# A change to a kernel

A Trainium2 kernel in Tile. Each change is traced through the code before it is run; then its result is given, and at the end why.

## The inputs

From the reference program:

~~~python
D_MODEL = 1024
BATCH = 1
SEQ = 2048
DEPTH = 1
HEAD_DIM = D_MODEL // 16
ATTN_HEADS = 6
ATTN_WIDTH = ATTN_HEADS * HEAD_DIM
ATTN_PATTERNS = ((128, 1), (512, 4), (2048, 16))
HEADS_PER_PATTERN = ATTN_HEADS // len(ATTN_PATTERNS)
CONV_GROUPS = 4
CONV_WIDTH = CONV_GROUPS * HEAD_DIM
CONV_TAPS = 31
LRU_HEADS = 6
LRU_WIDTH = LRU_HEADS * HEAD_DIM
LRU_CONV_TAPS = 4
LRU_C = 8.0
MIX_WIDTH = ATTN_WIDTH + CONV_WIDTH + LRU_WIDTH
D_FF = 4 * D_MODEL
RMS_EPS = 1e-6
LN_EPS = 1e-5
Q0 = 0
K0 = Q0 + ATTN_WIDTH
V0 = K0 + ATTN_WIDTH
CA0 = V0 + ATTN_WIDTH
CG0 = CA0 + CONV_WIDTH
LG0 = CG0 + CONV_WIDTH
LX0 = LG0 + LRU_WIDTH
IN_COLS = LX0 + LRU_WIDTH
kernel_name = "hymba_style_conv_dilattn_rglru_block"
_drawn_inputs = setup_inputs
def setup_inputs(seed: int = 0) -> dict:
    key = jax.random.key(seed)
    ks = jax.random.split(key, 20)
    n = jax.random.normal
    f32 = jnp.float32
    x = n(ks[0], (BATCH, SEQ, D_MODEL), f32)
    norm1_g = 1.0 + 0.02 * n(ks[1], (DEPTH, D_MODEL), f32)
    w_in = n(ks[2], (DEPTH, D_MODEL, IN_COLS), f32) * D_MODEL ** -0.5
    conv_dw_w = n(ks[3], (DEPTH, CONV_TAPS, CONV_WIDTH), f32) * CONV_TAPS ** -0.5
    conv_dw_b = 0.02 * n(ks[4], (DEPTH, CONV_WIDTH), f32)
    conv_ln_g = 1.0 + 0.02 * n(ks[5], (DEPTH, CONV_WIDTH), f32)
    conv_ln_b = 0.02 * n(ks[6], (DEPTH, CONV_WIDTH), f32)
    lru_conv_w = n(ks[7], (DEPTH, LRU_CONV_TAPS, LRU_WIDTH), f32) * LRU_CONV_TAPS ** -0.5
    lru_conv_b = 0.02 * n(ks[8], (DEPTH, LRU_WIDTH), f32)
    blk = LRU_WIDTH // LRU_HEADS
    lru_wa = n(ks[9], (DEPTH, LRU_HEADS, blk, blk), f32) * blk ** -0.5
    lru_ba = 0.02 * n(ks[10], (DEPTH, LRU_WIDTH), f32)
    lru_wx = n(ks[11], (DEPTH, LRU_HEADS, blk, blk), f32) * blk ** -0.5
    lru_bx = 0.02 * n(ks[12], (DEPTH, LRU_WIDTH), f32)
    a_c = jax.random.uniform(ks[13], (DEPTH, LRU_WIDTH), f32, 0.9, 0.999)
    a0 = a_c ** (1.0 / LRU_C)
    lru_lambda = jnp.log(a0) - jnp.log1p(-a0)
    w_out = n(ks[14], (DEPTH, MIX_WIDTH, D_MODEL), f32) * MIX_WIDTH ** -0.5
    norm2_g = 1.0 + 0.02 * n(ks[15], (DEPTH, D_MODEL), f32)
    w_up = n(ks[16], (DEPTH, D_MODEL, D_FF), f32) * D_MODEL ** -0.5
    w_down = n(ks[17], (DEPTH, D_FF, D_MODEL), f32) * D_FF ** -0.5
    final_g = 1.0 + 0.02 * n(ks[18], (D_MODEL,), f32)
    return {"x": x, "norm1_g": norm1_g, "w_in": w_in, "conv_dw_w": conv_dw_w, "conv_dw_b": conv_dw_b,
            "conv_ln_g": conv_ln_g, "conv_ln_b": conv_ln_b, "lru_conv_w": lru_conv_w, "lru_conv_b": lru_conv_b,
            "lru_wa": lru_wa, "lru_ba": lru_ba, "lru_wx": lru_wx, "lru_bx": lru_bx, "lru_lambda": lru_lambda,
            "w_out": w_out, "norm2_g": norm2_g, "w_up": w_up, "w_down": w_down, "final_g": final_g}
def setup_inputs(seed=0):
    import zlib
    import numpy as np
    out = dict(_drawn_inputs(seed))
    spreads = {}
    factors = {'norm1_g': 5.126,
     'conv_dw_b': 31.836,
     'conv_ln_g': 59.464,
     'conv_ln_b': 64.0,
     'lru_ba': 21.866,
     'lru_bx': 43.41,
     'norm2_g': 10.456,
     'final_g': 25.334,
     'lru_conv_b': 5.156}
    for name, (base, spread) in spreads.items():
        noise = np.random.default_rng([zlib.crc32(name.encode()), seed]).standard_normal(out[name].shape)
        drawn = base * np.exp(spread * noise) if base else spread * noise
        out[name] = __import__('jax').numpy.asarray(drawn.astype(out[name].dtype))
    for name, factor in factors.items():
        out[name] = (out[name] * factor).astype(out[name].dtype)
    return out
~~~

## The kernel

This version passes the check below.

~~~python
import numpy as np
import concourse.bass as bass
import concourse.tile as tile
from concourse import mybir
F32 = mybir.dt.float32
F32R = mybir.dt.float32r
AF = mybir.ActivationFunctionType
OP = mybir.AluOpType
PSUM = bass.MemoryType.PSUM
P = 128
D = 1024
S = 2048
HS = 1024
NB = 512
KT = D // P
F = 4096
HD = 64
CH = 4
TCKW = {"schedule_with_timeline_sim": False}
NCHUNK = F // P // CH
RMS_EPS = 1e-6
LN_EPS = 1e-5
TAPS = 31
LTAPS = 4
PATTERNS = ((128, 1), (512, 4), (2048, 16))
MASK = -1.0e30
LOW = -10_000_000
Q_T, K_T, V_T, CA_T, CG_T, LG_T, LX_T = 0, 3, 6, 9, 11, 13, 16
MIX_ORDER = [3, 4, 5, 6, 7, 0, 1, 2]
COLUMN_ORDER = [11, 9, 12, 10, 0, 3, 6, 1, 4, 7, 2, 5, 8, 16, 13, 17, 14, 18, 15]
VEC = {}
_n = 0
for _name, _w in (("norm1_g", KT), ("norm2_g", KT), ("final_g", KT), ("conv_dw_w", 2 * TAPS), ("conv_dw_b", 2),
                  ("conv_ln_g", 2), ("conv_ln_b", 2), ("lru_conv_w", 3 * LTAPS), ("lru_conv_b", 3),
                  ("lru_ba", 3), ("lru_bx", 3), ("lru_lambda", 3)):
    VEC[_name] = (_n, _w)
    _n += _w
VEC_N = _n
CONST_N = 6 * 256 + P
def shape_constants():
    c = np.zeros((P, CONST_N), np.float32)
    slopes = (2.0 ** (-8.0 * np.arange(1, 7) / 6)).astype(np.float32)
    i = np.arange(P)[:, None]
    j = np.arange(P)[None, :]
    for g, (window, dil) in enumerate(PATTERNS):
        if g < 2:
            prev, prev_ok = i + P - j, (i + P - j) <= window // dil
            own, own_ok = i - j, (i - j) >= 0
        else:
            same = (i // 64) == (j // 64)
            prev, prev_ok = 64 + (i % 64) - (j % 64), same
            own, own_ok = (i % 64) - (j % 64), same & ((i % 64) >= (j % 64))
        for h in range(2):
            s = slopes[2 * g + h]
            for n, (dist, ok) in enumerate(((prev, prev_ok), (own, own_ok))):
                bias = -s * (dil * dist).astype(np.float32)
                at = (2 * g + h) * 256 + n * P
                c[:, at:at + P] = np.where(ok, bias, np.float32(MASK))
    c[:, 6 * 256:] = np.eye(P, dtype=np.float32)
    return c
def body(tc, xt, w_in, w_out, w_up, w_down, vecs, lru_wa, lru_wx, consts, out):
    nc = tc.nc
    pools = []
    def pool(name, bufs, space=None):
        kw = {} if space is None else {"space": space}
        cm = tc.tile_pool(name=name, bufs=bufs, **kw)
        p = cm.__enter__()
        pools.append(cm)
        return p
    cst = pool("cst", 1)
    sp_ = pool("slots", 24)
    rp = pool("raw", 5)
    wp = pool("wsplit", 4)
    tp = pool("tmp", 3)
    rrp = pool("rows", 2)
    mp = pool("mix", 11)
    pm = pool("pmain", 4, PSUM)
    px = pool("pattn", 3, PSUM)
    pc = pool("pconv", 1, PSUM)
    head = pool("head", 1)
    def slot():
        return sp_.tile([P, HS], F32R, name="slot", tag="S")
    def acc_tile():
        return accp.tile([P, HS], F32, name="acc", tag="ACC")
    def z_tile():
        return head.tile([P, HS], F32, name="z", tag="Z", bufs=3)
    def wide_tile():
        return head.tile([P, HS + 32], F32, name="wide", tag="W", bufs=5)
    def work(h):
        return wide_tile() if h == 0 else mtile()
    def raw_tile():
        return rp.tile([P, NB], F32, name="raw", tag="RAW")
    def tmp_tile():
        return tp.tile([P, NB], F32, name="tmp", tag="T")
    def row_tile():
        return rrp.tile([P, HS], F32, name="row", tag="RR")
    def mtile():
        return mp.tile([P, 544], F32, name="m", tag="M")
    def main_bank():
        return pm.tile([P, NB], F32, name="mm", tag="mm")
    def mix_bank():
        return px.tile([P, NB], F32, name="mb", tag="mb")
    def conv_bank():
        return pc.tile([P, NB], F32, name="cb", tag="cb")
    def low():
        return tc.high_priority(offset=LOW)
    def first():
        return tc.high_priority()
    zscr = tc.dram_tile([9, P, S], F32, name="zscr")
    uscr = tc.dram_tile([2, P, S + 32], F32, name="uscr")
    lscr = tc.dram_tile([3, P, S + 32], F32, name="lscr")
    gscr = tc.dram_tile([3, P, S], F32, name="gscr")
    oscr = tc.dram_tile([3, P, S], F32, name="oscr")
    rscr = tc.dram_tile([3, 4, S], F32, name="rscr")
    wscr = tc.dram_tile([3, 2, S], F32, name="wscr")
    mscr = tc.dram_tile([8, P, S], F32, name="mscr")
    vec = cst.tile([P, VEC_N], F32, name="vec")
    nc.sync.dma_start(vec, vecs)
    con = cst.tile([P, CONST_N], F32, name="con")
    ident = con[:, 6 * 256:]
    ones_d = cst.tile([P, P], F32, name="ones_d")
    nc.gpsimd.memset(ones_d, 1.0 / D)
    ones_c = cst.tile([P, P], F32, name="ones_c")
    nc.gpsimd.memset(ones_c, 1.0 / 256)
    eps_r = cst.tile([P, 1], F32, name="eps_r")
    nc.gpsimd.memset(eps_r, RMS_EPS)
    eps_l = cst.tile([P, 1], F32, name="eps_l")
    nc.gpsimd.memset(eps_l, LN_EPS)
    wab = cst.tile([P, 6 * P], F32, name="wab")
    splus = cst.tile([P, 16], F32, name="splus")
    stat = [cst.tile([P, 96], F32, name=f"stat{h}") for h in range(2)]
    ncol = [cst.tile([P, 48], F32, name=f"ncol{h}") for h in range(2)]
    def v(name, i=0, n=1):
        at = VEC[name][0] + i
        return vec[:, at:at + n]
    def setup():
        nc.sync.dma_start(con, consts)
        nc.gpsimd.memset(wab, 0.0)
        for m, w in enumerate((lru_wa, lru_wx)):
            for t in range(3):
                for j in range(2):
                    at = (m * 3 + t) * P + j * HD
                    nc.sync.dma_start(wab[j * HD:(j + 1) * HD, at:at + HD], w[2 * t + j])
        zero = cst.tile([P, 32], F32, name="zero")
        nc.gpsimd.memset(zero, 0.0)
        for t in range(2):
            nc.sync.dma_start(uscr[t][:, 0:32], zero)
        for t in range(3):
            nc.sync.dma_start(lscr[t][:, 0:32], zero)
        lam = v("lru_lambda", 0, 3)
        w = [splus[:, 3 * i:3 * i + 3] for i in range(5)]
        nc.scalar.activation(w[0], lam, AF.Abs)
        nc.scalar.activation(w[0], w[0], AF.Exp, scale=-1.0)
        nc.vector.tensor_scalar(w[1], w[0], 2.0, None, op0=OP.add)
        nc.vector.reciprocal(w[1], w[1])
        nc.vector.tensor_tensor(w[0], w[0], w[1], OP.mult)
        nc.vector.tensor_tensor(w[1], w[0], w[0], OP.mult)
        nc.vector.memset(w[2], 1.0 / 19)
        for n in range(17, 0, -2):
            nc.vector.tensor_tensor(w[2], w[2], w[1], OP.mult)
            nc.vector.tensor_scalar(w[2], w[2], 1.0 / n, None, op0=OP.add)
        nc.vector.scalar_tensor_tensor(w[2], w[2], 2.0, w[0], op0=OP.mult, op1=OP.mult)
        nc.vector.tensor_scalar(w[3], lam, -1.0, 0.0, op0=OP.mult, op1=OP.max)
        nc.vector.tensor_add(w[2], w[2], w[3])
        nc.vector.tensor_scalar(w[3], w[2], 8.0, None, op0=OP.mult)
        nc.vector.tensor_scalar(w[4], w[2], -8.0, None, op0=OP.mult)
    def split(raw, h, l, scale=None):
        if scale is None:
            nc.scalar.copy(h, raw)
            nc.vector.tensor_sub(l, raw, h.bitcast(F32))
        else:
            nc.scalar.activation(h, raw, AF.Copy, scale=scale)
            nc.vector.scalar_tensor_tensor(l, raw, scale, h.bitcast(F32), op0=OP.mult, op1=OP.subtract)
    def load_w(src):
        raw = raw_tile()
        nc.sync.dma_start(raw, src)
        h = wp.tile([P, NB], F32R, name="wh", tag="WH")
        l = wp.tile([P, NB], F32R, name="wl", tag="WL")
        split(raw, h, l)
        return h, l
    def products(banks, w, n, a, first_, last_):
        wh, wl = w
        ah, al = a
        sl = slice(n * P, (n + 1) * P)
        for b, bank in enumerate(banks):
            cols = slice(b * NB, (b + 1) * NB)
            nc.tensor.matmul(bank, wh[:, sl], ah[:, cols], start=first_, stop=False)
        for b, bank in enumerate(banks):
            cols = slice(b * NB, (b + 1) * NB)
            nc.tensor.matmul(bank, wh[:, sl], al[:, cols], start=False, stop=False)
        for b, bank in enumerate(banks):
            cols = slice(b * NB, (b + 1) * NB)
            nc.tensor.matmul(bank, wl[:, sl], ah[:, cols], start=False, stop=last_)
    def sum_squares(sq, k, blk, src):
        cols = slice(blk * NB, (blk + 1) * NB)
        if k == 0:
            nc.scalar.activation(sq[:, cols], src, AF.Square)
        else:
            t = tmp_tile()
            nc.scalar.activation(t, src, AF.Square)
            nc.vector.tensor_add(sq[:, cols], sq[:, cols], t)
    def mean_bank(sq, blk, bank):
        nc.tensor.matmul(bank, ones_d, sq[:, blk * NB:(blk + 1) * NB], start=True, stop=True)
        return bank
    def groups(tiles, first_pair, last_pair):
        out_, i = [], 0
        n = len(tiles)
        if first_pair:
            out_.append(tiles[:3])
            i = 3
        stop = n - 2 if last_pair else n
        while i < stop:
            out_.append(tiles[i:i + 1])
            i += 1
        if last_pair:
            out_.append(tiles[stop:])
        return out_
    def project(src, group, acts, nk, evac, hook=None):
        banks = [[main_bank() if i < 2 else mix_bank() for _ in range(2)] for i in range(len(group))]
        w = {}
        for k in range(nk):
            while len(acts) < k + 1:
                acts.more()
            if hook is not None and k == hook[0]:
                hook[1]()
            for i, t in enumerate(group):
                if k % 4 == 0:
                    w[i] = load_w(src(t, k // 4))
                products(banks[i], w[i], k % 4, acts[k], k == 0, k == nk - 1)
            while len(acts) < (min(k + 2, nk) if k < 4 else nk):
                acts.more()
        for i, t in enumerate(group):
            evac(t, banks[i])
    last_x = [None]
    def inproj(h):
        sq = row_tile()
        class Acts(list):
            def more(self):
                k = len(self)
                hh, ll = slot(), slot()
                for blk in range(2):
                    cols = slice(blk * NB, (blk + 1) * NB)
                    raw = raw_tile()
                    dma = nc.sync.dma_start(raw, xt[k][:, h * HS + blk * NB:h * HS + (blk + 1) * NB])
                    if h == 0:
                        last_x[0] = dma
                    split(raw, hh[:, cols], ll[:, cols], v("norm1_g", k))
                    sum_squares(sq, k, blk, raw)
                self.append((hh, ll))
        acts = Acts()
        if h:
            while len(acts) < KT:
                acts.more()
        cols_ = groups(COLUMN_ORDER, h == 0, True)
        r1 = row_tile()
        def norm():
            for blk in range(2):
                cols = slice(blk * NB, (blk + 1) * NB)
                bank = mean_bank(sq, blk, main_bank() if h else (mix_bank, conv_bank)[blk]())
                nc.scalar.activation(r1[:, cols], bank, AF.Sqrt, bias=eps_r)
                nc.vector.reciprocal(r1[:, cols], r1[:, cols])
        gates = {}
        held = []
        tok = slice(h * HS, (h + 1) * HS)
        ptok = slice(32 + h * HS, 32 + (h + 1) * HS)
        def evac(t, banks):
            z = z_tile()
            for b, bank in enumerate(banks):
                cols = slice(b * NB, (b + 1) * NB)
                r = r1[:, cols]
                zc = z[:, cols]
                if t < CA_T:
                    g = t % 3
                    src = bank
                    if g == 1:
                        zc = zc.rearrange("p (r s) -> p s r", r=4)
                        src = bank.rearrange("p (s r) -> p s r", r=4)
                        r = r.rearrange("p (s r) -> p s r", r=4)
                    elif g == 2:
                        zc = z.rearrange("p (r s) -> p s r", r=16)[:, b * 32:(b + 1) * 32, :]
                        src = bank.rearrange("p (s r) -> p s r", r=16)
                        r = r.rearrange("p (s r) -> p s r", r=16)
                    if t < K_T:
                        nc.vector.scalar_tensor_tensor(zc, src, HD ** -0.5, r, op0=OP.mult, op1=OP.mult)
                    else:
                        nc.vector.tensor_mul(zc, src, r)
                else:
                    nc.vector.tensor_mul(zc, bank, r)
                    if CA_T <= t < CG_T:
                        nc.vector.tensor_mul(zc, zc, gates[t - CA_T][:, cols])
            if t < CA_T:
                nc.sync.dma_start(zscr[t][:, tok], z)
            elif t < CG_T:
                nc.sync.dma_start(uscr[t - CA_T][:, ptok], z)
            elif t < LG_T:
                nc.scalar.activation(z, z, AF.Sigmoid)
                gates[t - CG_T] = z
            elif t < LX_T:
                nc.scalar.activation(z, z, AF.Gelu_apprx_tanh)
                nc.sync.dma_start(gscr[t - LG_T][:, tok], z)
            else:
                nc.sync.dma_start(lscr[t - LX_T][:, ptok], z)
        for n, grp in enumerate(cols_):
            src = lambda t, q: w_in[t][:, q * NB:(q + 1) * NB]
            if n == 0 and h == 0:
                project(src, grp, acts, KT, evac, (KT - 2, norm))
            elif n == 0:
                project(src, grp, acts, KT, lambda t, b_: held.append((t, b_)))
                norm()
                for t, b_ in held:
                    evac(t, b_)
            else:
                project(src, grp, acts, KT, evac)
    def conv_mixer(h):
        n = HS if h == 0 else NB
        for t0 in range(h * HS, (h + 1) * HS, n):
            ys = []
            for t in range(2):
                u = work(h)
                nc.sync.dma_start(u[:, :n + 30], uscr[t][:, t0 + 2:t0 + n + 32])
                a = work(h)[:, :n]
                nc.vector.tensor_scalar(a, u[:, 0:n], v("conv_dw_w", t * TAPS), v("conv_dw_b", t), op0=OP.mult, op1=OP.add)
                for k in range(1, TAPS):
                    nc.vector.scalar_tensor_tensor(a, u[:, k:k + n], v("conv_dw_w", t * TAPS + k), a, op0=OP.mult, op1=OP.add)
                ys.append(a)
            for c in range(0, n, NB):
                yc = [a[:, c:c + NB] for a in ys]
                s = work(h)[:, :NB]
                nc.vector.tensor_add(s, yc[0], yc[1])
                bank = conv_bank()
                with first():
                    nc.tensor.matmul(bank, ones_c, s, start=True, stop=True)
                for a in yc:
                    nc.vector.tensor_sub(a, a, bank)
                q0 = work(h)[:, :NB]
                nc.scalar.activation(s, yc[0], AF.Square)
                nc.scalar.activation(q0, yc[1], AF.Square)
                nc.vector.tensor_add(q0, q0, s)
                bank = conv_bank()
                with first():
                    nc.tensor.matmul(bank, ones_c, q0, start=True, stop=True)
                nc.scalar.activation(s, bank, AF.Sqrt, bias=eps_l)
                nc.vector.reciprocal(s, s)
                for t, a in enumerate(yc):
                    nc.vector.tensor_mul(a, a, s)
                    nc.scalar.activation(a, a, AF.Silu, scale=v("conv_ln_g", t), bias=v("conv_ln_b", t))
                    nc.sync.dma_start(mscr[3 + t][:, t0 + c:t0 + c + NB], a)
    state = cst.tile([P, 3], F32, name="state")
    def lru_mixer(h):
        n = HS if h == 0 else NB
        for t0 in range(h * HS, (h + 1) * HS, n):
            for t in range(3):
                x = work(h)
                nc.sync.dma_start(x[:, :n + 3], lscr[t][:, t0 + 29:t0 + n + 32])
                gg = work(h)[:, :n]
                nc.sync.dma_start(gg, gscr[t][:, t0:t0 + n])
                u = work(h)[:, :n]
                nc.vector.tensor_scalar(u, x[:, 0:n], v("lru_conv_w", t * LTAPS), v("lru_conv_b", t), op0=OP.mult, op1=OP.add)
                for k in range(1, LTAPS):
                    nc.vector.scalar_tensor_tensor(u, x[:, k:k + n], v("lru_conv_w", t * LTAPS + k), u, op0=OP.mult, op1=OP.add)
                r, i = work(h)[:, :n], work(h)[:, :n]
                for m, (dst, name) in enumerate(((r, "lru_ba"), (i, "lru_bx"))):
                    for c in range(0, n, NB):
                        bank = conv_bank()
                        with first():
                            nc.tensor.matmul(bank, wab[:, (m * 3 + t) * P:(m * 3 + t + 1) * P], u[:, c:c + NB], start=True, stop=True)
                        nc.scalar.activation(dst[:, c:c + NB], bank, AF.Sigmoid, bias=v(name, t))
                nc.vector.tensor_mul(u, u, i)
                a = work(h)[:, :n]
                nc.scalar.activation(a, r, AF.Exp, scale=splus[:, 12 + t:13 + t])
                nc.scalar.activation(r, r, AF.Tanh, scale=splus[:, 9 + t:10 + t])
                nc.scalar.activation(i, a, AF.Square)
                nc.vector.scalar_tensor_tensor(r, i, 1.0, r, op0=OP.add, op1=OP.mult)
                nc.scalar.activation(r, r, AF.Sqrt)
                nc.vector.tensor_mul(u, u, r)
                init = 0.0 if t0 == 0 else state[:, t:t + 1]
                nc.vector.tensor_tensor_scan(i, a, u, init, OP.mult, OP.add)
                if t0 + n < S:
                    nc.vector.tensor_copy(state[:, t:t + 1], i[:, n - 1:n])
                nc.vector.tensor_mul(gg, gg, i)
                nc.sync.dma_start(mscr[5 + t][:, t0:t0 + n], gg)
    def attn_batch(h, g, bt):
        c0 = h * HS + bt * NB
        q = mtile()[:, :NB]
        nc.sync.dma_start(q, zscr[Q_T + g][:, c0:c0 + NB])
        k = mtile()[:, :NB]
        nc.sync.dma_start(k, zscr[K_T + g][:, c0:c0 + NB])
        vv = mtile()[:, :NB]
        nc.sync.dma_start(vv, zscr[V_T + g][:, c0:c0 + NB])
        back = (P, NB, HS)[g]
        lead = 1 if g == 0 else 4
        has_prev = c0 - back >= 0
        kp = vp = None
        if has_prev:
            kp = mtile()[:, :lead * P]
            nc.sync.dma_start(kp, zscr[K_T + g][:, c0 - back:c0 - back + lead * P])
            vp = mtile()[:, :lead * P]
            nc.sync.dma_start(vp, zscr[V_T + g][:, c0 - back:c0 - back + lead * P])
        def to_tokens(src, n):
            bank = mix_bank()
            with first():
                for u in range(n):
                    nc.tensor.transpose(bank[:, u * P:(u + 1) * P], src[:, u * P:(u + 1) * P], ident)
            dst = mtile()[:, :n * P]
            nc.scalar.copy(dst, bank[:, :n * P])
            return dst
        vt = to_tokens(vv, 4)
        vpt = to_tokens(vp, lead) if has_prev else None
        ob = mix_bank()
        for u in range(4):
            sl = slice(u * P, (u + 1) * P)
            if g == 0:
                prev = (k, vt, slice((u - 1) * P, u * P)) if u else ((kp, vpt, slice(0, P)) if has_prev else None)
            else:
                prev = (kp, vpt, sl) if has_prev else None
            unit = g * 8 + bt * 4 + u
            top = stat[h][:, 4 * unit:4 * unit + 2]
            tot = stat[h][:, 4 * unit + 2:4 * unit + 4]
            neg = ncol[h][:, 2 * unit:2 * unit + 2]
            s = mix_bank()
            sb = mtile()[:, :NB]
            for j in range(2):
                hp = slice(j * HD, (j + 1) * HD)
                lo = 0 if prev else P
                with first():
                    if prev:
                        nc.tensor.matmul(s[:, j * 256:j * 256 + P], q[hp, sl], prev[0][hp, prev[2]], start=True, stop=True)
                    nc.tensor.matmul(s[:, j * 256 + P:j * 256 + 256], q[hp, sl], k[hp, sl], start=True, stop=True)
                at = (2 * g + j) * 256
                nc.vector.tensor_tensor_reduce(
                    sb[:, j * 256 + lo:j * 256 + 256], s[:, j * 256 + lo:j * 256 + 256], con[:, at + lo:at + 256],
                    1.0, -3.0e38, OP.add, OP.max, top[:, j:j + 1])
            nc.vector.tensor_scalar(neg, top, -1.0, None, op0=OP.mult)
            for j in range(2):
                lo = 0 if prev else P
                pj = sb[:, j * 256 + lo:j * 256 + 256]
                nc.scalar.activation(pj, pj, AF.Exp, bias=neg[:, j:j + 1], accum_out=tot[:, j:j + 1])
            pt = mix_bank()
            with first():
                for n in range(4):
                    if n % 2 or prev:
                        nc.tensor.transpose(pt[:, n * P:(n + 1) * P], sb[:, n * P:(n + 1) * P], ident)
            ps = mtile()[:, :NB]
            if prev:
                nc.scalar.copy(ps, pt)
            else:
                for j in range(2):
                    nc.scalar.copy(ps[:, j * 256 + P:j * 256 + 256], pt[:, j * 256 + P:j * 256 + 256])
            for j in range(2):
                hp = slice(j * HD, (j + 1) * HD)
                with first():
                    if prev:
                        pc = slice(prev[2].start + j * HD, prev[2].start + (j + 1) * HD)
                        nc.tensor.matmul(ob[hp, sl], prev[1][:, pc], ps[:, j * 256:j * 256 + P], start=True, stop=False)
                    oc = slice(u * P + j * HD, u * P + (j + 1) * HD)
                    nc.tensor.matmul(ob[hp, sl], vt[:, oc], ps[:, j * 256 + P:j * 256 + 256], start=not prev, stop=True)
        return ob
    def attn_pattern(h, g):
        t0 = h * HS
        if g < 2:
            for bt in range(2):
                ob = attn_batch(h, g, bt)
                o = mtile()[:, :NB]
                if g == 0:
                    nc.scalar.copy(o, ob)
                else:
                    nc.scalar.copy(o.rearrange("p (s r) -> p r s", r=4), ob.rearrange("p (r s) -> p r s", r=4))
                nc.sync.dma_start(oscr[g][:, t0 + bt * NB:t0 + (bt + 1) * NB], o)
        else:
            o = [mtile()[:, :NB] for _ in range(2)]
            for bt in range(2):
                ob = attn_batch(h, g, bt).rearrange("p (r s) -> p r s", r=8)
                for b in range(2):
                    dst = o[b].rearrange("p (s r) -> p r s", r=16)[:, bt * 8:(bt + 1) * 8, :]
                    nc.scalar.copy(dst, ob[:, :, b * 32:(b + 1) * 32])
            for b in range(2):
                nc.sync.dma_start(oscr[g][:, t0 + b * NB:t0 + (b + 1) * NB], o[b])
    def stat_rows(h, g, b):
        bank = mix_bank()
        with first():
            if g < 2:
                for u in range(4):
                    unit = g * 8 + b * 4 + u
                    dst = bank[0:4, u * P:(u + 1) * P] if g == 0 else bank[0:4, u:NB:4]
                    nc.tensor.transpose(dst, stat[h][:, 4 * unit:4 * unit + 4], ident)
            else:
                eye = ident.rearrange("p (j s) -> p j s", j=2)[:, :, b * 32:(b + 1) * 32]
                rows = bank[0:4, :].rearrange("p (s r) -> p r s", r=16)
                for u in range(8):
                    unit = 16 + u
                    nc.tensor.matmul(rows[:, 2 * u:2 * u + 2, :], stat[h][:, 4 * unit:4 * unit + 4], eye, start=True, stop=True)
        row = mtile()
        nc.scalar.copy(row[0:4, :NB], bank[0:4, :])
        nc.sync.dma_start(rscr[g][:, h * HS + b * NB:h * HS + (b + 1) * NB], row[0:4, :NB])
    def combine(h):
        t0 = h * HS
        for g in range(3):
            for b in range(2):
                stat_rows(h, g, b)
        ml = mtile()
        m = ml[:, 0:48].rearrange("p (g w) -> p g w", g=3)
        l = ml[:, 48:96].rearrange("p (g w) -> p g w", g=3)
        top, tot = ml[:, 96:112], ml[:, 112:128]
        for g in range(3):
            for dst, k in ((m, 0), (l, 2)):
                for j in range(2):
                    nc.sync.dma_start(dst[j * HD:(j + 1) * HD, g, :],
                                      rscr[g][k + j, t0:t0 + HS].rearrange("(c w) -> c w", w=16))
        def wide(a):
            return a.unsqueeze(1).to_broadcast([P, 3, 16])
        nc.vector.tensor_max(top, m[:, 0, :], m[:, 1, :])
        nc.vector.tensor_max(top, top, m[:, 2, :])
        nc.vector.tensor_tensor(m, m, wide(top), OP.subtract)
        nc.scalar.activation(m, m, AF.Exp)
        nc.vector.tensor_tensor(l, l, m, OP.mult)
        nc.vector.tensor_add(tot, l[:, 0, :], l[:, 1, :])
        nc.vector.tensor_add(tot, tot, l[:, 2, :])
        nc.vector.reciprocal(tot, tot)
        nc.vector.tensor_tensor(m, m, wide(tot), OP.mult)
        for g in range(3):
            for j in range(2):
                nc.sync.dma_start(wscr[g][j, t0:t0 + HS].rearrange("(c w) -> c w", w=16), m[j * HD:(j + 1) * HD, g, :])
        for b in range(2):
            c = slice(t0 + b * NB, t0 + (b + 1) * NB)
            for g in range(3):
                w = mtile()[:, :NB]
                for j in range(2):
                    nc.sync.dma_start(w[j * HD:(j + 1) * HD, :], wscr[g][j:j + 1, c].to_broadcast([HD, NB]))
                o = mtile()[:, :NB]
                nc.sync.dma_start(o, oscr[g][:, c])
                nc.vector.tensor_mul(o, o, w)
                nc.sync.dma_start(mscr[g][:, c], o)
    def mixers(h):
        with low():
            conv_mixer(h)
            for g in range(3):
                attn_pattern(h, g)
            lru_mixer(h)
            combine(h)
    def outproj(h, hook=None):
        acts = []
        for k in MIX_ORDER:
            hh, ll = slot(), slot()
            for blk in range(2):
                cols = slice(blk * NB, (blk + 1) * NB)
                raw = raw_tile()
                nc.sync.dma_start(raw, mscr[k][:, h * HS + blk * NB:h * HS + (blk + 1) * NB])
                split(raw, hh[:, cols], ll[:, cols])
            acts.append((hh, ll))
        sq = row_tile()
        x1 = [None] * KT
        order = []
        def evac(d, banks):
            x1[d] = acc_tile()
            for b, bank in enumerate(banks):
                cols = slice(b * NB, (b + 1) * NB)
                raw = raw_tile()
                nc.sync.dma_start(raw, xt[d][:, h * HS + b * NB:h * HS + (b + 1) * NB])
                nc.vector.tensor_add(x1[d][:, cols], bank, raw)
                sum_squares(sq, len(order), b, x1[d][:, cols])
            order.append(d)
        xs = [None] * KT
        def split_x1(d):
            hh, ll = slot(), slot()
            for b in range(2):
                cols = slice(b * NB, (b + 1) * NB)
                split(x1[d][:, cols], hh[:, cols], ll[:, cols], v("norm2_g", d))
            xs[d] = (hh, ll)
        for n, grp in enumerate(groups(list(range(KT)), False, True)):
            project(lambda t, q: w_out[t][:, q * NB:(q + 1) * NB], grp, acts, KT, evac, (4, hook) if n == 0 and hook else None)
            if grp[-1] < 4:
                split_x1(grp[-1])
        for d in range(4, KT):
            split_x1(d)
        return x1, xs, sq
    def mlp(h, x1, xs, sq):
        ms = row_tile()
        def rescale():
            for b in range(2):
                cols = slice(b * NB, (b + 1) * NB)
                bank = mean_bank(sq, b, main_bank())
                nc.scalar.activation(ms[:, cols], bank, AF.Identity, bias=eps_r)
            for d in range(KT):
                for b in range(2):
                    cols = slice(b * NB, (b + 1) * NB)
                    nc.vector.tensor_mul(x1[d][:, cols], x1[d][:, cols], ms[:, cols])
            for b in range(2):
                cols = slice(b * NB, (b + 1) * NB)
                nc.vector.reciprocal(ms[:, cols], ms[:, cols])
        def settle():
            for d in range(KT):
                for b in range(2):
                    cols = slice(b * NB, (b + 1) * NB)
                    nc.vector.tensor_mul(x1[d][:, cols], x1[d][:, cols], ms[:, cols])
        def absorb(d, bank, cols, ss):
            nc.vector.tensor_add(x1[d][:, cols], x1[d][:, cols], bank)
            if ss is not None:
                if d == 0:
                    nc.scalar.activation(ss[:, cols], x1[d][:, cols], AF.Square)
                else:
                    t = tmp_tile()[:, :cols.stop - cols.start]
                    nc.scalar.activation(t, x1[d][:, cols], AF.Square)
                    nc.vector.tensor_add(ss[:, cols], ss[:, cols], t)
        def finish(ss, cols):
            bank = main_bank()[:, :cols.stop - cols.start]
            nc.tensor.matmul(bank, ones_d, ss[:, cols], start=True, stop=True)
            nc.scalar.activation(ss[:, cols], bank, AF.Sqrt, bias=eps_r)
            nc.vector.reciprocal(ss[:, cols], ss[:, cols])
            for d in range(KT):
                nc.vector.scalar_tensor_tensor(x1[d][:, cols], x1[d][:, cols], v("final_g", d), ss[:, cols], op0=OP.mult, op1=OP.mult)
                nc.sync.dma_start(out[d][:, h * HS + cols.start:h * HS + cols.stop], x1[d][:, cols])
        for c in range(NCHUNK):
            ffs = []
            last = c == NCHUNK - 1
            ss = row_tile() if last else None
            def evac_up(t, banks):
                hh, ll = slot(), slot()
                for b, bank in enumerate(banks):
                    cols = slice(b * NB, (b + 1) * NB)
                    r = tmp_tile()
                    nc.scalar.activation(r, bank, AF.Relu)
                    nc.vector.tensor_mul(r, r, r)
                    if last:
                        nc.vector.tensor_mul(r, r, ms[:, cols])
                    split(r, hh[:, cols], ll[:, cols])
                ffs.append((hh, ll))
            for i in range(CH):
                project(lambda t, q: w_up[t][:, q * NB:(q + 1) * NB], [c * CH + i], xs, KT, evac_up)
                if c == 0 and i == 1:
                    rescale()
                if last and i == 0:
                    settle()
            def evac_down(d, banks):
                for b, bank in enumerate(banks):
                    absorb(d, bank, slice(b * NB, (b + 1) * NB), ss)
            if last and h == 1:
                wd = []
                for d in range(KT):
                    if d < 5:
                        pair = [mp.tile([P, NB], F32R, name="wd", tag="M") for _ in range(2)]
                    elif d % 2:
                        big = [slot(), slot()]
                        pair = [t[:, :NB] for t in big]
                    else:
                        pair = [t[:, NB:] for t in big]
                    raw = raw_tile()
                    nc.sync.dma_start(raw, w_down[c][d])
                    split(raw, *pair)
                    wd.append(pair)
                todo = None
                for cols in (slice(0, 512), slice(512, 768), slice(768, 1024)):
                    for d in range(KT):
                        bank = main_bank()[:, :cols.stop - cols.start]
                        for k in range(CH):
                            sl = slice(k * P, (k + 1) * P)
                            nc.tensor.matmul(bank, wd[d][0][:, sl], ffs[k][0][:, cols], start=k == 0, stop=False)
                            nc.tensor.matmul(bank, wd[d][0][:, sl], ffs[k][1][:, cols], start=False, stop=False)
                            nc.tensor.matmul(bank, wd[d][1][:, sl], ffs[k][0][:, cols], start=False, stop=k == CH - 1)
                        absorb(d, bank, cols, ss)
                        if d == 2 and todo is not None:
                            finish(ss, todo)
                    todo = cols
                finish(ss, todo)
            else:
                for d in range(KT):
                    project(lambda t, q: w_down[c][t], [d], ffs, CH, evac_down)
        def close():
            for b in range(2):
                finish(ss, slice(b * NB, (b + 1) * NB))
        return close
    inproj(0)
    with tc.issue_after(last_x[0].ins):
        setup()
    mixers(0)
    inproj(1)
    pools.pop().__exit__(None, None, None)
    accp = pool("acc", 8)
    mixers(1)
    close = mlp(0, *outproj(0))
    mlp(1, *outproj(1, close))
    for cm in reversed(pools):
        cm.__exit__(None, None, None)
_LAUNCH = (("xt", (KT, P, S)), ("w_in", (19, P, KT * P)), ("w_out", (KT, P, KT * P)), ("w_up", (F // P, P, KT * P)),
           ("w_down", (NCHUNK, KT, P, CH * P)), ("vecs", (P, VEC_N)), ("lru_wa", (6, HD, HD)), ("lru_wx", (6, HD, HD)),
           ("consts", (P, CONST_N)))
def kernel(**inputs):
    import concourse.bacc as bacc
    from concourse.bass_utils import run_bass_kernel_spmd
    a = {k: np.asarray(x) for k, x in inputs.items()}
    def lhs(w, m):
        return w.reshape(KT, P, m, P).transpose(2, 1, 0, 3).reshape(m, P, KT * P)
    def chan(x):
        return x.reshape(-1, x.shape[-1] // P, P).transpose(2, 1, 0).reshape(P, -1)
    arrays = {
        "xt": a["x"][0].T.reshape(KT, P, S),
        "w_in": lhs(a["w_in"][0], 19),
        "w_out": lhs(a["w_out"][0].reshape(KT, P, D)[MIX_ORDER].reshape(D, D), KT),
        "w_up": lhs(a["w_up"][0], F // P),
        "w_down": a["w_down"][0].reshape(NCHUNK, CH, P, KT, P).transpose(0, 3, 2, 1, 4).reshape(NCHUNK, KT, P, CH * P),
        "vecs": np.concatenate([chan(a[n] if n == "final_g" else a[n][0]) for n in VEC], axis=1),
        "lru_wa": a["lru_wa"][0],
        "lru_wx": a["lru_wx"][0],
        "consts": shape_constants(),
    }
    arrays = {f"in_{k}": np.ascontiguousarray(x) for k, x in arrays.items()}
    nc = bacc.Bacc("TRN2", target_bir_lowering=False, num_devices=1)
    args = [nc.dram_tensor(f"in_{n}", shape, F32, kind="ExternalInput").ap() for n, shape in _LAUNCH]
    out = nc.dram_tensor("out", (KT, P, S), F32, kind="ExternalOutput").ap()
    with tile.TileContext(nc, **TCKW) as tc:
        body(tc, *args, out)
    r = run_bass_kernel_spmd(nc, [arrays], core_ids=[0])
    got = r.results[0]["out"]
    return np.ascontiguousarray(got.reshape(D, S).T).reshape(1, S, D)
~~~

## The check

Each version is built for the chip and then run in the instruction-level simulator with its race detector on. The run must end, and the outputs must be finite and agree with the reference within bounds. A version can fail by a data race, a semaphore race, a deadlock, NaN or inf, wrong values, a read of memory that it has not written, or a refusal by the build. The simulator fills memory that was never written with NaN and refuses most reads of bytes that still belong to an earlier tile. Tile gives a tile its slot at its first write; tiles of one tag take their slots in the order in which the code first writes them, while other ready work may be reordered; a deadlock over slots is found when the kernel is built. The race detector takes semaphore waits and drains, with what follows from them, as order. Queue order serves between TensorE's matmuls and transposes, except in the row-tile case below; on another engine it does not order a compute instruction's write after an earlier compute instruction's read, whatever the distance. It also counts as data races, when nothing orders them, two engines on one PSUM bank and 32-partition quadrant, reads included; two matmuls from different row tiles of one tiling mode into one bank and quadrant; and two Pool instructions in which different Q7 cores both read or both write the same 16 partitions, the cores being counted from each operand's start partition. A wait on an engine's compute instruction covers its earlier compute instructions. Most reads of SBUF or PSUM bytes last written under another tensor's name are refused, padding included.

## Change 1, to the kernel above

~~~diff
--- before.py
+++ after.py
@@ -96,6 +96,8 @@
         return rrp.tile([P, HS], F32, name="row", tag="RR")
     def mtile():
         return mp.tile([P, 544], F32, name="m", tag="M")
+    def work_r(h):
+        return (head.tile([P, HS + 32], F32R, name="wr", tag="W", bufs=5) if h == 0 else mp.tile([P, 544], F32R, name="mr", tag="M"))[:, :NB]
     def main_bank():
         return pm.tile([P, NB], F32, name="mm", tag="mm")
     def mix_bank():
@@ -122,6 +124,10 @@
     nc.gpsimd.memset(ones_d, 1.0 / D)
     ones_c = cst.tile([P, P], F32, name="ones_c")
     nc.gpsimd.memset(ones_c, 1.0 / 256)
+    ones_dr = cst.tile([P, P], F32R, name="ones_dr")
+    nc.scalar.copy(ones_dr, ones_d)
+    ones_cr = cst.tile([P, P], F32R, name="ones_cr")
+    nc.scalar.copy(ones_cr, ones_c)
     eps_r = cst.tile([P, 1], F32, name="eps_r")
     nc.gpsimd.memset(eps_r, RMS_EPS)
     eps_l = cst.tile([P, 1], F32, name="eps_l")
@@ -199,8 +205,15 @@
             t = tmp_tile()
             nc.scalar.activation(t, src, AF.Square)
             nc.vector.tensor_add(sq[:, cols], sq[:, cols], t)
+    def total(bank, ones, src, new):
+        h, l = new(), new()
+        split(src, h, l)
+        nc.tensor.matmul(bank, ones, h, start=True, stop=False)
+        nc.tensor.matmul(bank, ones, l, start=False, stop=True)
+    def tmp_r(n=NB):
+        return tp.tile([P, NB], F32R, name="tr", tag="T")[:, :n]
     def mean_bank(sq, blk, bank):
-        nc.tensor.matmul(bank, ones_d, sq[:, blk * NB:(blk + 1) * NB], start=True, stop=True)
+        total(bank, ones_dr, sq[:, blk * NB:(blk + 1) * NB], tmp_r)
         return bank
     def groups(tiles, first_pair, last_pair):
         out_, i = [], 0
@@ -329,7 +342,7 @@
                 nc.vector.tensor_add(s, yc[0], yc[1])
                 bank = conv_bank()
                 with first():
-                    nc.tensor.matmul(bank, ones_c, s, start=True, stop=True)
+                    total(bank, ones_cr, s, lambda: work_r(h))
                 for a in yc:
                     nc.vector.tensor_sub(a, a, bank)
                 q0 = work(h)[:, :NB]
@@ -338,7 +351,7 @@
                 nc.vector.tensor_add(q0, q0, s)
                 bank = conv_bank()
                 with first():
-                    nc.tensor.matmul(bank, ones_c, q0, start=True, stop=True)
+                    total(bank, ones_cr, q0, lambda: work_r(h))
                 nc.scalar.activation(s, bank, AF.Sqrt, bias=eps_l)
                 nc.vector.reciprocal(s, s)
                 for t, a in enumerate(yc):
~~~

### Trace

1. The hunks in order.
 - `work_r(h)`: a new F32R tile, `[P, HS + 32]` on tag "W" of `head` (bufs=5) for h == 0, or `[P, 544]` on tag "M" of `mix` (bufs 11) for h == 1, sliced to 512 columns.
 - `ones_dr`, `ones_cr`: two `[P, P]` F32R tiles in `cst`, each written by a ScalarE copy of a memset tile.
 - `total` and `tmp_r`: `total` takes two new tiles, splits its source and issues two matmuls into one bank. `tmp_r` draws from tag "T" (3 slots).
 - `mean_bank` calls `total` with `tmp_r`.
 - First conv site: `s` goes through `total` with `work_r(h)`.
 - Second conv site: `q0` goes through `total` with `work_r(h)`.

2. Space, since `cst` grows. Per partition: slots 24 × 4096 = 98304; raw 5 × 2048 = 10240; wsplit 8 × 2048 = 16384; tmp 3 × 2048 = 6144; rows 2 × 4096 = 8192; mix 11 × 2176 = 23936. These make 163200. `head` holds Z 3 × 4096 = 12288 and W 5 × 4224 = 21120, making 196608. `cst` before the change: vec 116 × 4 = 464 (480 padded to 32), con 6656, two ones tiles 1024, two eps tiles 64, wab 3072, splus 64, stat 768, ncol 384, zero 128, state 32, so 12672; with 1024 more, 13696. The total is 210304. The Trainium skill's SBUF page gives about 208 KiB usable on trn2, which is 212992. About 2.6 KiB remain. The F32R tiles on "W", "M" and "T" have the sizes of the F32 tiles there, so no slot grows. Space closes.

3. Who writes `ones_dr` and `ones_cr`? `nc.scalar.copy(ones_dr, ones_d)` follows `nc.gpsimd.memset(ones_d, 1.0 / D)`, and the same holds for the pair of `ones_c`. Both stand in `body` before `inproj(0)`, and Tile tracks the read after write. The values are 2^-10 and 2^-8, powers of two, so a reduced-mantissa rounding loses nothing.

4. Operands of `total`. `split(src, h, l)` with no scale runs `nc.scalar.copy(h, raw)` and `nc.vector.tensor_sub(l, raw, h.bitcast(F32))`; these write F32R into SBUF with 4-byte elements and F32 sources. The matmuls take F32R for both operands, 128 columns stationary and 512 moving, into one 2 KiB bank. The accumulation flags are `start=True, stop=False` then `start=False, stop=True`, both over the same columns and quadrants, so the second adds to the first. The sum of h and l restores the source up to a small residual. Legality and values close.

5. Does `mean_bank` run out of tag "T"? Each call takes h and l, two of three slots. In `inproj`, the earlier "T" tiles are the `t` of `sum_squares`, each free after its `tensor_add`. For blk 0, h and l are freed by the two matmuls, which need only the bank and the tiles themselves. For blk 1, the third slot and a freed one serve. In `rescale` the calls are alike; the `r` tiles of `evac_up` die after `split`. At most two "T" tiles must be held at once by `total`, so no cycle arises here.

6. Does the lambda see the right `h`? `lambda: work_r(h)` is made in `conv_mixer(h)`, so it closes over that function's argument; `total`'s own local `h` is a different scope. With h = 0 the tiles are on "W", with h = 1 on "M". Correct.

7. Slots of tag "W", `conv_mixer(0)`, n = 1024, one trip of t0. Five slots.
 - t = 0: `u` (call it u0) and `a` (a0). t = 1: u1 and a1. Four slots are in use; `ys` keeps a0 and a1.
 - u0 and u1 are last read by tap 30 of `nc.vector.scalar_tensor_tensor(a, u[:, k:k + n], ...)`, after which two slots are free again.
 - c = 0: `s = work(h)[:, :NB]` is the fifth tile.
 - First `total`: h1 takes u0's slot, l1 takes u1's. Held: a0, a1, s, h1, l1, exactly five. The matmuls need nothing further, so h1 and l1 free. This site closes.

8. Second site, same trip. `q0 = work(h)[:, :NB]` is first written by `nc.scalar.activation(q0, yc[1], AF.Square)` and takes one of the two freed slots. Is `s` dead by now? No: `nc.scalar.activation(s, yc[0], AF.Square)` rewrites the same tile, `nc.vector.tensor_add(q0, q0, s)` reads it, and after the matmul `nc.scalar.activation(s, bank, AF.Sqrt, bias=eps_l)` writes it again; `nc.vector.tensor_mul(a, a, s)` reads it last. So `s` keeps its slot across the whole of the second `total`.
 - h2 is written by `nc.scalar.copy(h, raw)` and takes the last free slot. Held: a0, a1, s, q0, h2, five of five.
 - l2 is first written by `nc.vector.tensor_sub(l, raw, ...)`, and needs a sixth slot.

9. Can any of the five be released before l2 is written?
 - q0 is `raw`, read by that very `tensor_sub`, so it is released only after it.
 - h2 is read by the same `tensor_sub` through the bitcast and by the first matmul, so it is held until the subtract is done.
 - a0 and a1 are read by `nc.vector.tensor_mul(a, a, s)` and written out by the DMA after the second mean; for c = 0 they also carry columns 512 to 1023 of the next trip.
 - s waits for `bank`, which the second matmul finishes from l2.
 Each release depends on l2, and l2 waits for a release. Reordering does not help, because every one of these edges is a data dependency inside one chain. Tag "W" also serves `lru_mixer(0)`, whose tiles are first written later and free nothing here.

10. Was there slack before? The earlier chain held a0, a1, s and q0, four tiles, so five slots were enough. The change raises the peak to six.

11. `conv_mixer(1)` on "M", 11 slots: a0, a1, s, q0, h, l make six. The attention tiles of that tag are first written afterwards, so this site would fit.

12. PSUM. `cb` has one bank. The first `bank` is read by the two `tensor_sub` and then freed for the second; two matmuls on one bank by TensorE over full 128 rows are in queue order. No conflict is added.

13. Weighing. Operands, values, PSUM, `cst` space and tags "T" and "M" close. Tag "W" does not: in the first column block of `conv_mixer(0)`, the residual tile of the second `total` needs a sixth slot of five, on every schedule. Slot cycles are found when the kernel is built, before any simulation. The forecast is a deadlock over slots.

Verdict before the run: it deadlocks (chance of passing: 3 in 100).

### Result

The version deadlocked.

~~~text
DeadlockException: Deadlock detected!
Tile wr_1661 (needed by I-1663, InstTensorTensor from kernel.py::176) is waiting for a slot of tag 'W' of pool 'head' (bufs=5); all of that tag's slots are held by wide_1578, wide_1612, wide_1644, wide_1655, wr_1660.
If the tiles on a line above must be live at the same time, raise bufs= for their tag or give some of them another tag.
  line 722, in kernel: with tile.TileContext(nc, **TCKW) as tc:
~~~

## Trying a fix

Steps 8 and 9 found it: wr_1661 is l2; wide_1578, wide_1612, wide_1644, wide_1655 and wr_1660 are a0, a1, s, q0 and h2, all bufs=5. Only the later Sqrt keeps wide_1644 held; giving that output a fresh tile ends the old s at the add into q0.

~~~diff
--- before.py
+++ after.py
@@ -353,4 +353,5 @@
                 with first():
                     total(bank, ones_cr, q0, lambda: work_r(h))
+                s = work(h)[:, :NB]
                 nc.scalar.activation(s, bank, AF.Sqrt, bias=eps_l)
                 nc.vector.reciprocal(s, s)
~~~

The second total then holds a0, a1, q0, h2 and l2, five of five, since the old s frees at the add into q0. The fresh s is first written after both matmuls, when q0, h2 and l2 can go. In the next column block its first total waits for that s only until the two multiplies, which need nothing newer. Tag "M" stays below 11 and no space is added. A value or scheduling fault that the deadlock hid is the remaining, small risk. Chance of passing: 90 in 100.

The patched version passed the check.

The run confirms that the fresh `s` breaks the cycle and that no hidden fault fails the check; the patched version was not run on a chip. The patch cures the fault for the check and keeps every line of the change. Tag "M" has room for its six tiles, so no other place needs mending.

## Why change 1 failed

The rule that decides the case is in the check's text: a tile takes its slot at its first write, and a deadlock over slots is found when the kernel is built. Five slots of tag "W" cannot serve a sixth tile whose first write gates the release of all five. Before the change each mean read its source directly, so the second site needed only the two `a` tiles, `s` and `q0`.

On a chip. The build stops while the instructions are being ordered, so no program exists and nothing reaches a chip.

The trace in hindsight. The forecast was right. Steps 8 and 9 decided it: "Held: a0, a1, s, q0, h2, five of five", with l2 needing a sixth.

Step 11 is false in "The attention tiles of that tag are first written afterwards": `mixers(0)` runs `attn_pattern` and `combine` before `conv_mixer(1)`, so `mtile()` tiles of tag "M" are first written earlier as well as later. Its count of six on 11 slots recounts correctly.

The sums of step 2 recount to 210304, with about 2,500 bytes left. The failing version stopped at the build, so its run tested no values or races. The patched version keeps the F32R sums at all sites and passed, which bears out the findings on values, PSUM and tags "T" and "M" for that version.

To carry over. When a helper draws two new tiles from a tag with few slots, count at each call site every tile of that tag still to be read or written, including a scratch tile reused after the helper's result. Where the count exceeds the slots, check that the first write of the tile left without a slot does not itself gate every release.
